# A change to a kernel

A Trainium2 kernel in raw Bass. Each change is traced through the code before it is run; then its result is given, and at the end why.

## The inputs

From the reference program:

~~~python
D_MODEL = 1024
BATCH = 1
SEQ = 256
DEPTH = 2
HEAD_DIM = 64
N_MIX_HEADS = 12
SWA_KV_HEADS = 3
SWA_WINDOW = 128
DIL_GROUPS = ((128, 1), (512, 4), (2048, 16))
DIL_HEADS = 4
MAX_DIL = 16
N_MEM = 256
MEM_HEADS = 4
BLOCK = 128
N_BUCKETS = 32
MAX_DISTANCE = 2048
D_FF = 3584
N_EXPERTS = 8
TOP_K = 2
EPS = 1e-5
NEG = -1e30
SWA_IN = N_MIX_HEADS * HEAD_DIM + 2 * SWA_KV_HEADS * HEAD_DIM + MEM_HEADS * HEAD_DIM
DIL_IN = len(DIL_GROUPS) * 3 * DIL_HEADS * HEAD_DIM + MEM_HEADS * HEAD_DIM
SWA_CAT = N_MIX_HEADS * HEAD_DIM + MEM_HEADS * HEAD_DIM
DIL_CAT = DIL_HEADS * HEAD_DIM + MEM_HEADS * HEAD_DIM
kernel_name = "hybrid_swa_sink_dilated_moe_trunk"
_drawn_inputs = setup_inputs
def setup_inputs(seed: int = 0) -> dict:
    key = jax.random.key(seed)
    ks = iter(jax.random.split(key, 32))
    f32 = jnp.float32
    n_even, n_odd = (DEPTH + 1) // 2, DEPTH // 2
    def nrm(shape, scale):
        return jax.random.normal(next(ks), shape, f32) * scale
    def gain(shape):
        return 1.0 + nrm(shape, 0.02)
    d = D_MODEL
    return {
        "x": nrm((BATCH, SEQ, d), 1.0),
        "mem": nrm((BATCH, N_MEM, d), 1.0),
        "rel_bias_table": nrm((N_BUCKETS, N_MIX_HEADS), 0.2),
        "mem_norm": gain((d,)),
        "norm_mix": gain((DEPTH, d)),
        "norm_ffn": gain((DEPTH, d)),
        "final_norm": gain((d,)),
        "swa_w_in": nrm((n_even, d, SWA_IN), d ** -0.5),
        "swa_sinks": nrm((n_even, N_MIX_HEADS), 0.5),
        "swa_w_mem_kv": nrm((n_even, d, 2 * MEM_HEADS * HEAD_DIM), d ** -0.5),
        "swa_w_out": nrm((n_even, SWA_CAT, d), SWA_CAT ** -0.5),
        "dil_w_in": nrm((n_odd, d, DIL_IN), d ** -0.5),
        "dil_w_mem_kv": nrm((n_odd, d, 2 * MEM_HEADS * HEAD_DIM), d ** -0.5),
        "dil_w_out": nrm((n_odd, DIL_CAT, d), DIL_CAT ** -0.5),
        "ffn_gate": nrm((n_even, d, D_FF), d ** -0.5),
        "ffn_up": nrm((n_even, d, D_FF), d ** -0.5),
        "ffn_down": nrm((n_even, D_FF, d), D_FF ** -0.5),
        "router": nrm((n_odd, d, N_EXPERTS), d ** -0.5),
        "moe_gate": nrm((n_odd, N_EXPERTS, d, D_FF), d ** -0.5),
        "moe_up": nrm((n_odd, N_EXPERTS, d, D_FF), d ** -0.5),
        "moe_down": nrm((n_odd, N_EXPERTS, D_FF, d), D_FF ** -0.5),
    }
def setup_inputs(seed=0):
    import zlib
    import numpy as np
    out = dict(_drawn_inputs(seed))
    spreads = {}
    factors = {'mem_norm': 6.672,
     'norm_mix': 5.164,
     'final_norm': 7.513,
     'swa_sinks': 6.37,
     'norm_ffn': 3.579}
    for name, (base, spread) in spreads.items():
        noise = np.random.default_rng([zlib.crc32(name.encode()), seed]).standard_normal(out[name].shape)
        drawn = base * np.exp(spread * noise) if base else spread * noise
        out[name] = __import__('jax').numpy.asarray(drawn.astype(out[name].dtype))
    for name, factor in factors.items():
        out[name] = (out[name] * factor).astype(out[name].dtype)
    return out
~~~

## The kernel

This version passes the check below. Parts that the changes do not touch are left out, as marked.

~~~python
from contextlib import ExitStack
import numpy as np
import concourse.bass as bass
from concourse import mybir
F32 = mybir.dt.float32
F32R = mybir.dt.float32r
I32 = mybir.dt.int32
ACT = mybir.ActivationFunctionType
ALU = mybir.AluOpType
AX = mybir.AxisListType
P = 128
D = 1024
SEQ = 256
TILES = SEQ // P
KT = D // P
DFF = 3584
FCH = 512
STEPS = DFF // FCH
FT = FCH // P
NE = 8
HD = 64
NH = 12
# ... lines 23 to 27 left out
RAW = 6
HIS = 4
LOS = 3
UNIT = 2048
SWA_IN = 1408
DIL_IN = 2560
HALF = P // 2
PAIRS = NE // 2
COLS = 2 * NE
RLEN = 3 * P
CHUNKS = (
# ... lines 39 to 44 left out
FFN_UNITS = STEPS * 6
PAIR_UNITS = 2 * FFN_UNITS
ROUNDS = PAIR_UNITS // RAW
def plan_units():
    first, n, ffn = [], 0, None
# ... lines 50 to 55 left out
FIRST, FFN0, MOE0 = plan_units()
C_SI, C_SO, C_DI, C_DO = 2, 5, 7, 12
# ... lines 58 to 98 left out
def by_units_in(w, width):
    e, _, cols = w.shape
# ... lines 101 to 110 left out
def wait(eng, sem, value):
    if not isinstance(value, int) or value > 0:
        eng.wait_ge(sem, value)
def free(ap, *dims):
    return bass.AP(ap.tensor, ap.offset, [list(ap.ap[0])] + [list(d) for d in dims])
def trunk(nc, x, mem, rel_bias_table, mem_norm, norm_mix, norm_ffn, final_norm, swa_w_in, swa_sinks,
# ... lines 117 to 128 left out
    with ctx:
        def sb(name, shape, dt=F32, scope=ctx):
            return scope.enter_context(nc.sbuf_tensor(name, shape, dt))
        def sem(name):
            return ctx.enter_context(nc.semaphore(name))
        raw = sb("raw", [P, RAW, UNIT])
        whi = sb("whi", [P, HIS, UNIT], F32R)
        wlo = sb("wlo", [P, LOS, UNIT], F32R)
        h = sb("h", [P, TILES, D])
# ... lines 138 to 147 stand in the diff
        yhi_b = sb("yhi_b", [P, D], F32R)
        ylo_b = sb("ylo_b", [P, D], F32R)
        mats = sb("mats", [P, 5 * P + 112])
        stats = sb("stats", [P, 272])
        ident, anti, before, ones, iota1 = (mats[:, i * P:(i + 1) * P] for i in range(5))
# ... lines 153 to 155 left out
        mem_gain = stats[:, 128:128 + KT]
        part_sum, part_mean = stats[:, 144:146], stats[:, 148:150]
        ssq, std, rstd = stats[:, 0:12], stats[:, 16:28], stats[:, 32:44]
        with ExitStack() as mix:
# ... lines 160 to 162 left out
            oraw = sb("oraw", [P, TILES, ITEMS, HD], scope=mix)
            sm = sb("sm", [P, 512], scope=mix)
        with ExitStack() as glu:
            thi = sb("thi", [P, FT, SEQ], F32R, scope=glu)
            tlo = sb("tlo", [P, FT, SEQ], F32R, scope=glu)
            silu = sb("silu", [P, TILES, FCH], scope=glu)
            act_h = sb("act_h", [P, TILES, FCH], scope=glu)
            nhi = sb("nhi", [P, TILES, D], F32R, scope=glu)
            nlo = sb("nlo", [P, TILES, D], F32R, scope=glu)
# ... lines 172 to 178 stand in the diff
            both_halves = sb("both_halves", [P, HALF], scope=glu)
            rt = sb("rt", [P, 728], scope=glu)
            rw = sb("rw", [P, KT, NE], scope=glu)
            pos = sb("pos", [P, TILES, COLS], scope=glu)
            comb = sb("comb", [P, TILES, COLS], scope=glu)
            jobs_i = sb("jobs_i", [1, 2 + COLS], I32, scope=glu)
        with ExitStack() as early:
            sb("under_proj", [P, TILES, DIL_IN], scope=early)
            onehot = [sb("onehot0", [33, RLEN], scope=early), sb("onehot1", [99, RLEN], scope=early)]
# ... lines 188 to 192 left out
        ps = ctx.enter_context(nc.psum_tensor("ps", [P, 8, 512], F32))
        x_in, ident_in, const_in, out_done = sem("x_in"), sem("ident_in"), sem("const_in"), sem("out_done")
        first_in, first_hi, first_lo = sem("first_in"), sem("first_hi"), sem("first_lo")
        mem_in = [sem("mem_in0"), sem("mem_in1")]
        onehot_in, table_in, sink_in, rw_in = sem("onehot_in"), sem("table_in"), sem("sink_in"), sem("rw_in")
        gain_in, x_gain_in = [sem("gain_in0"), sem("gain_in1")], sem("x_gain_in")
        mem_gain_in, mem_gain_turned, mem_gain_ready = (
            sem("mem_gain_in"), sem("mem_gain_turned"), sem("mem_gain_ready"))
        eps_set, warm_set = sem("eps_set"), sem("warm_set")
        raw_full = [sem(f"raw_full{i}") for i in range(RAW)]
        hi_ready, lo_ready, units_done = sem("hi_ready"), sem("lo_ready"), sem("units_done")
        table_one, rows_mm, rows_sb, rows_out, bias_in = (
            sem("table_one"), sem("rows_mm"), sem("rows_sb"), sem("rows_out"), sem("bias_in"))
        sq_done, std_done, rstd_done, hn_done = sem("sq_done"), sem("std_done"), sem("rstd_done"), sem("hn_done")
        tr_done, xhi_ready, xlo_ready = sem("tr_done"), sem("xhi_ready"), sem("xlo_ready")
        chunk_done, ev_act, ev_dve, y0_done = sem("chunk_done"), sem("ev_act"), sem("ev_dve"), sem("y0_done")
        qkT_done, qk_ready, s_done, nmr_done, nm_ready = (
            sem("qkT_done"), sem("qk_ready"), sem("s_done"), sem("nmr_done"), sem("nm_ready"))
        p_ready, pT_done, pT_ready, o_done, o_out = (
            sem("p_ready"), sem("pT_done"), sem("pT_ready"), sem("o_done"), sem("o_out"))
        fexp_in, fexp_out, cat_done, heads_mixed = (
            sem("fexp_in"), sem("fexp_out"), sem("cat_done"), sem("heads_mixed"))
        dve_chain = sem("dve_chain")
        g_done, silu_ready, act_ready, t_done, thi_ready, tlo_ready = (
            sem("g_done"), sem("silu_ready"), sem("act_ready"), sem("t_done"), sem("thi_ready"), sem("tlo_ready"))
        zero_set, ffn_added = sem("zero_set"), sem("ffn_added")
        xtf_ready, logit_done, top_in, top_exp, rank_in, rank_done, comb_ready, table_ready = (
# ... lines 220 to 227 stand in the diff
        up_turned, up_added = sem("up_turned"), sem("up_added")
        silu_b, act_b, thi_b, tlo_b = sem("silu_b"), sem("act_b"), sem("thi_b"), sem("tlo_b")
        pairs_ready, y_half = sem("pairs_ready"), sem("y_half")
        yhi_ready, ylo_ready, sc_done, h_added = sem("yhi_ready"), sem("ylo_ready"), sem("sc_done"), sem("h_added")
        part_sq, part_ms = sem("part_sq"), sem("part_ms")
# ... lines 233 to 239 left out
            items[0].append((1152 + m * HD, m * HD, 256 + m * HD))
            items[1].append((2304 + m * HD, m * HD, 256 + m * HD))
        def kv(layer, i, t, col):
            src = proj[:, t, col:col + HD] if i < NH else memkv[:, layer, t, col:col + HD]
# ... lines 244 to 250 stand in the diff
        def normed(k, t):
            return 2 * (k - 1) + t + 1
        def source_norm(c):
# ... lines 254 to 258 left out
        def uses(c, rounds):
# ... lines 260 to 263 left out
        def part(x3, half, t):
# ... lines 265 to 275 left out
        def small_folded(part):
            return ps[:, B_GB, (1 - part) * FT * HALF:(2 - part) * FT * HALF]
        def turned_half(bank, half):
            return ps[:, bank, :].rearrange("p (k t) -> p k t", k=FT)[:, :, half * HALF:(half + 1) * HALF]
        def turned_both(bank):
            return ps[:, bank, :].rearrange("p (k two t) -> p k t two", k=FT, two=2)
        def small_act():
            return small_h[:, 1, :].rearrange("p (k t) -> p k t", k=FT)
        def small_sums(part):
# ... lines 285 to 292 stand in the diff
            col = 768 - CHUNKS[C_SI + 1][3]
            return dst, free(ps[:, 4 + 2 * ((C_SI + 1) % 2) + t, col:col + 1], (HD, 3), (0, 2), (1, HD))
        def span(c):
            for k, (_, width, rows_, _) in enumerate(CHUNKS):
# ... lines 297 to 300 left out
        def _(sp):
            for t in range(TILES):
                sp.dma_start(memx[:, t, :], mem[0, t * P:(t + 1) * P, :]).then_inc(mem_in[t], 16)
            def load(c, rounds, src):
                wait(sp, lo_ready, c + RAW * rounds - RAW + 1)
                dst = raw[:, c % RAW, 0:span(c)].rearrange("p (k f) -> p k f", k=src.shape[-2])
                sp.dma_start(dst, src).then_inc(raw_full[c % RAW], 16)
# ... lines 308 to 369 left out
        def _(pool):
# ... lines 371 to 391 left out
            def load_bias(layer):
                b = bias_rows[layer]
                for n in range(3):
                    src = bass.AP(b.tensor, b.offset + 4 * n * RLEN, [[1, P], [RLEN, 4], [1, SEQ]])
                    pool.dma_start(bias[:, 4 * n:4 * n + 4, :], src).then_inc(bias_in, 16)
# ... lines 397 to 406 left out
        def _(act):
            act.dma_start(mats[:, 0:2 * P], index_mats[:, 0:2 * P]).then_inc(ident_in, 16)
            act.dma_start(gain_rows[:, :], gains[0].rearrange("(k p) -> k p", k=KT)).then_inc(mem_gain_in, 16)
            nxt = [0]
            preloads = [0]
            def cut(c, rounds):
                act.wait_ge(raw_full[c % RAW], 16 * uses(c, rounds))
                wait(act, units_done, c + RAW * rounds - HIS + 1)
                act.activation(whi[:, c % HIS, 0:span(c)], raw[:, c % RAW, 0:span(c)], ACT.Copy).then_inc(hi_ready, 1)
            def cut_upto(n):
                while nxt[0] < n:
                    cut(nxt[0], 0)
                    nxt[0] += 1
# ... lines 420 to 435 left out
            def xT_hi(op, t):
                if (op, t) == (T_FFN0, 0):
                    act.wait_ge(chunk_done, C_SO + 2)
                elif op == T_MIX1:
                    act.wait_ge(units_done, FFN0 + FFN_UNITS - 4)
                elif (op, t) != (T_MIX0, 0):
                    wait(act, units_done, XT_FREE[op])
                for b, half in token_banks(op, t):
                    act.wait_ge(tr_done, TR0[op] + b + 1)
                    act.activation(part(xhi, half, t), four(b), ACT.Copy).then_inc(xhi_ready, 1)
            def mem_hi(half):
                for t in range(TILES):
                    b = 2 * t + half
                    act.wait_ge(tr_done, TR0[T_MEM] + b + 1)
                    for j in range(4):
                        kt = 4 * half + j
# ... lines 452 to 463 left out
            def attention(layer):
                base = ITEMS * layer
                for n in range(ITEMS + 1):
                    if n < ITEMS and n % 2 == 0:
# ... lines 468 to 470 left out
                        act.activation(qk[:, pair % 2, :], ps[:, 0, :], ACT.Copy).then_inc(qk_ready, 1)
# ... lines 472 to 474 left out
                    if n >= 1:
                        i = n - 1
                        bank = score_bank(i)
# ... lines 478 to 493 left out
            def glu_thi(t, ev, unit, dst):
                act.wait_ge(t_done, ev + 1)
                wait(act, units_done, unit)
# ... lines 497 to 501 left out
            act.activation(mem_gain, ps[:, 4, 0:KT], ACT.Copy).then_inc(mem_gain_ready, 1)
# ... lines 503 to 524 left out
            act.wait_ge(units_done, FIRST[C_SI])
            xT_hi(T_MIX0, 0)
            for layer in range(2):
                act.wait_ge(rows_mm, layer + 1)
                act.activation(rows[:, layer, :], ps[0:NH, 4 + layer, 0:RLEN], ACT.Copy, scale=8.0).then_inc(rows_sb, 1)
# ... lines 530 to 594 left out
            def route_turned(t):
                for b, half in token_banks(T_ROUTE, t):
                    act.wait_ge(tr_done, TR0[T_ROUTE] + b + 1)
                    act.activation(part(xtf, half, t), four(b), ACT.Copy).then_inc(xtf_ready, 1)
            def n_hi(t):
                act.wait_ge(hn_done, normed(4, t))
                act.activation(nhi[:, t, :], hn[:, t, :], ACT.Copy).then_inc(nhi_ready, 1)
# ... lines 602 to 606 left out
            n_hi(1)
            preload(ACT.Exp)
            cut_upto(MOE0 + 2)
            cut_upto(MOE0 + 3)
# ... lines 611 to 621 stand in the diff
                act.activation(gate[:, :], ps[:, B_GATE, 0:2], ACT.Copy).then_inc(put_now, 1)
            def y_hi(odd, b):
                dst = (yhi, yhi_b)[odd]
                act.activation(dst[:, b * 512:(b + 1) * 512], ps[:, B_Y[odd][b], :], ACT.Copy, scale=gate[:, odd:odd + 1])\
                    .then_inc(yhi_ready, 1)
            def large_silu(pair, s, unit):
                act.wait_ge(units_done, unit)
                act.activation(silu[:, 0, :], ps[:, B_GA, :], ACT.Silu).then_inc(silu_a, 1)
            def large_thi(pair, s):
                act.wait_ge(turned_a, STEPS * pair + s + 1)
                act.activation(thi[:, :, 0:P], ps[:, B_GA, :].rearrange("p (k t) -> p k t", k=FT), ACT.Copy)\
                    .then_inc(thi_a, 1)
            def sums_of(part, unit):
                act.wait_ge(units_done, unit)
                act.activation(small_sums(part), four((B_UB, B_GB)[part]), ACT.Copy).then_inc(sums_out, 1)
            def small_silu(pair, s):
                act.wait_ge(folded, STEPS * pair + s + 1)
                act.activation(small_h[:, 0, :], small_folded(1), ACT.Silu).then_inc(silu_b, 1)
# ... lines 640 to 651 stand in the diff
                    for b in range(2):
                        y_hi(1, b)
                for i in range(3, 7):
                    cut(MOE0 + i, r)
                large_silu(pair, 0, pair_unit(pair, 3))
# ... lines 657 to 659 left out
                sums_of(0, pair_unit(pair, 5))
# ... lines 661 to 663 left out
                with act.Fori(1, STEPS) as s:
                    c, rs = MOE0 - 4, r + 2 * s
# ... lines 666 to 677 left out
                    for i in range(9, 11):
                        cut(c + i, rs)
                    sums_of(1, unit + 7)
                    for i in range(11, 13):
                        cut(c + i, rs)
                    large_thi(pair, s)
                    cut(c + 13, rs)
                cut(MOE0 + PAIR_UNITS - 2, r)
                small_silu(pair, STEPS - 1)
                if final:
                    small_thi(pair, STEPS - 1)
# ... lines 689 to 698 stand in the diff
            with act.Fori(0, middle) as k:
                experts(k + 1)
            experts(middle + 1, final=True)
            preload(ACT.Sqrt)
            act.wait_ge(units_done, pair_unit(middle + 1, PAIR_UNITS - 3))
            for b in range(2):
                y_hi(0, b)
            act.wait_ge(y_half, 1)
            y_hi(1, 0)
            act.wait_ge(units_done, pair_unit(middle + 1, PAIR_UNITS - 1))
# ... lines 709 to 721 left out
        def _(dve):
# ... lines 723 to 728 left out
            def cut(c, rounds):
                dve.wait_ge(hi_ready, c + RAW * rounds + 1)
                wait(dve, units_done, c + RAW * rounds - LOS + 1)
                n = span(c)
                dve.tensor_tensor(wlo[:, c % LOS, 0:n], raw[:, c % RAW, 0:n], whi[:, c % HIS, 0:n].bitcast(F32),
                                  ALU.subtract).then_inc(lo_ready, 1)
            def cut_upto(n):
                while nxt[0] < n:
                    cut(nxt[0], 0)
                    nxt[0] += 1
# ... lines 739 to 743 left out
            def gained(k, t, src, signal, value):
                dve.wait_ge(signal, value)
                wait_gain(k)
                dve.tensor_tensor(hn[:, t, :], src[:, t, :], gain[:, k % 2, :], ALU.mult).then_inc(hn_done, 1)
# ... lines 748 to 763 left out
            def mem_lo(half):
                dve.wait_ge(mem_gain_ready, 1)
                for t in range(TILES):
                    b = 2 * t + half
                    dve.wait_ge(xhi_ready, TILES * half + t + 1)
                    for j in range(4):
                        kt = 4 * half + j
                        cols = slice(t * P, (t + 1) * P)
# ... lines 772 to 775 left out
            def chunk_out(c, dst):
                k = source_norm(c)
                own = rstd[:, 2 * k + 1:2 * k + 2]
                cut_upto(FIRST[c] + CHUNKS[c][2] // 4 + 2)
                dve.wait_ge(rstd_done, 2 * k + 2)
                dve.wait_ge(units_done, FIRST[c] + CHUNKS[c][2] // 4)
                if c == C_SI + 1:
                    dve.tensor_scalar(*keys_twice(1), own, None, ALU.mult)
                dve.tensor_scalar(dst, ps[:, chunk_bank(c, 1), 0:CHUNKS[c][1]], own, None, ALU.mult).then_inc(ev_dve, 1)
            def chunk_add(c, t):
                cols = slice(CHUNKS[c][3], CHUNKS[c][3] + 512)
                if t == 0:
                    dve.wait_ge(chunk_done, c + 1)
                else:
                    dve.wait_ge(units_done, FIRST[c] + CHUNKS[c][2] // 4)
# ... lines 791 to 795 left out
            def attention(layer, factors, weights):
                base = ITEMS * layer
                for n in range(1, ITEMS + 3):
                    i = n - 1
                    if i < ITEMS:
                        dve.wait_ge(s_done, base + i + 1)
                        bank = score_bank(i)
# ... lines 803 to 845 left out
            def factors0():
# ... lines 847 to 854 left out
                dve.tensor_tensor(es, nm2, sink2, ALU.subtract).then_inc(fexp_in, 1)
# ... lines 856 to 892 left out
            def glu_tlo(t, ev, both):
                hi, lo = both
                dve.wait_ge(thi_ready, ev + 1)
                dve.tensor_tensor(lo, ps[:, B_G[t], :].rearrange("p (k t) -> p k t", k=FT), hi.bitcast(F32),
                                  ALU.subtract).then_inc(tlo_ready, 1)
            dve.memset(hn[:, 0, 0:SEQ], 0.0).then_inc(warm_set, 1)
# ... lines 899 to 902 left out
            for j in range(4):
# ... lines 904 to 907 left out
                cols = slice(j * 512, (j + 1) * 512)
                dve.tensor_tensor(wlo[:, 0, cols], raw[:, 0, cols], whi[:, 0, cols].bitcast(F32), ALU.subtract)\
                    .then_inc(first_lo if j < 3 else lo_ready, 1)
# ... lines 911 to 978 left out
            def ffn_add(t):
                if t == 0:
                    dve.wait_ge(y0_done, 1)
                else:
                    dve.wait_ge(units_done, FFN0 + FFN_UNITS)
# ... lines 984 to 1017 left out
            dve.tensor_tensor(both_halves[:, :], ident[:, 0:HALF], ident[:, HALF:P], ALU.add).then_inc(halves_set, 1)
# ... lines 1019 to 1032 left out
            own = free(rt[:, 0:1], (NE, 2), (1, NE), (0, NE))
# ... lines 1034 to 1042 left out
            dve.tensor_tensor(ex, l3, free(top, (1, 2), (0, NE)), ALU.subtract).then_inc(top_in, 1)
# ... lines 1044 to 1058 left out
            link(dve.tensor_tensor(less.rearrange("p (e f) -> p e f", f=NE), free(ordered[:, 0:1], (0, NE), (1, NE)),
                                   free(ordered[:, 0:1], (1, NE), (0, NE)), ALU.is_lt))
            link(dve.tensor_reduce(count_rank, less.rearrange("p (e f) -> p e f", f=NE), AX.X, ALU.add))
            link(dve.tensor_tensor(one3, free(count_rank[:, 0:1], (0, NE), (1, NE)),
                                   free(job_rank[:, 0:1], (1, NE), (0, NE)), ALU.is_equal))
# ... lines 1064 to 1072 stand in the diff
                link(dve.tensor_tensor(number, one3, free(expert_no[:, 0:1], (0, NE), (1, NE)), ALU.mult))
                link(dve.tensor_reduce(rt[:, 528:536], number, AX.X, ALU.add))
                dve.tensor_copy(jobs_i[0:1, 2:2 + NE], rt[0:1, 528:536])
                dve.tensor_copy(jobs_i[0:1, 2 + NE:2 + 2 * NE], rt[0:1, 528:536]).then_inc(table_ready, 1)
# ... lines 1077 to 1085 left out
            def rest_of_jobs():
                load_of_job, over, last_over = rt[:, 536:544], rt[:, 544:552], rt[:, 552:560]
                dve.tensor_tensor(pos[:, :, NE:COLS], pos[:, :, 0:NE], free(room[:, 0:1], (0, 2), (1, NE)), ALU.subtract)
                link(dve.tensor_tensor(load_of, one3, free(counts[:, 0:1], (0, NE), (1, NE)), ALU.mult))
# ... lines 1090 to 1093 left out
                dve.tensor_scalar(rt[:, 561:562], rt[:, 560:561], PAIRS - 2.0, None, ALU.add)
                link(dve.tensor_scalar(rt[:, 562:563], rt[:, 560:561], float(PAIRS), None, ALU.add))
                dve.tensor_copy(jobs_i[0:1, 0:2], rt[0:1, 561:563]).then_inc(pairs_ready, 1)
            def build_pick(pair):
# ... lines 1098 to 1110 stand in the diff
                    dve.wait_ge(yhi_ready, 4 * pair + 2 * odd + 1 + b)
                    dve.scalar_tensor_tensor(lo[:, b * 512:(b + 1) * 512], ps[:, B_Y[odd][b], :], gate[:, odd:odd + 1],
                                             hi[:, b * 512:(b + 1) * 512].bitcast(F32), ALU.mult, ALU.subtract)\
                        .then_inc(ylo_ready, 1)
            def add_scattered(pair):
                for n in range(4):
                    dve.wait_ge(sc_done, 4 * pair + 1 + n)
                    t, b = n // 2, n % 2
                    dve.tensor_tensor(h[:, t, b * 512:(b + 1) * 512], h[:, t, b * 512:(b + 1) * 512],
                                      ps[:, B_SC[n], :], ALU.add).then_inc(h_added, 1)
            def large_mul(pair, s):
                dve.wait_ge(silu_a, STEPS * pair + s + 1)
                dve.tensor_tensor(act_h[:, 0, :], ps[:, B_UA, :], silu[:, 0, :], ALU.mult).then_inc(act_a, 1)
            def large_tlo(pair, s):
                dve.wait_ge(thi_a, STEPS * pair + s + 1)
                dve.tensor_tensor(tlo[:, :, 0:P], ps[:, B_GA, :].rearrange("p (k t) -> p k t", k=FT),
                                  thi[:, :, 0:P].bitcast(F32), ALU.subtract).then_inc(tlo_a, 1)
            def small_up(pair, s):
                dve.wait_ge(up_turned, STEPS * pair + s + 1)
                dve.tensor_reduce(small_act(), turned_both(B_UB), mybir.AxisListType.X, ALU.add).then_inc(up_added, 1)
            def small_mul(pair, s):
                dve.wait_ge(silu_b, STEPS * pair + s + 1)
                dve.wait_ge(up_added, STEPS * pair + s + 1)
                dve.tensor_tensor(small_h[:, 1, :], small_h[:, 1, :], small_h[:, 0, :], ALU.mult)\
                    .then_inc(act_b, 1)
            def small_tlo(pair, s):
                dve.wait_ge(thi_b, STEPS * pair + s + 1)
                dve.tensor_tensor(small_t(1), small_act(), small_t(0).bitcast(F32), ALU.subtract).then_inc(tlo_b, 1)
            def experts(pair, first=False, final=False):
# ... lines 1140 to 1154 left out
                with dve.Fori(1, STEPS) as s:
                    c, rs = MOE0 - 4, r + 2 * s
# ... lines 1157 to 1176 left out
                if final:
                    small_mul(pair, STEPS - 1)
                    cut(MOE0 + PAIR_UNITS - 2, r)
                    small_tlo(pair, STEPS - 1)
                    cut(MOE0 + PAIR_UNITS - 1, r)
                else:
                    cut(MOE0 + PAIR_UNITS - 2, r)
                    small_mul(pair, STEPS - 1)
# ... lines 1185 to 1194 stand in the diff
            dve.wait_ge(pairs_ready, 1)
            middle = dve.value_load(jobs_i[0:1, 0:1], min_val=PAIRS - 2, max_val=2 * PAIRS - 2)
            with dve.Fori(0, middle) as k:
                experts(k + 1)
            experts(middle + 1, final=True)
            for odd in range(2):
                y_lo(middle + 1, odd)
            def add_half(b, t):
                cols = slice(b * 512, (b + 1) * 512)
                dve.wait_ge(sc_done, 4 * middle + 4 + 2 * b + t + 1)
                dve.tensor_tensor(h[:, t, cols], h[:, t, cols], ps[:, B_SC_LAST[2 * t + b], :], ALU.add).then_inc(h_added, 1)
# ... lines 1206 to 1215 left out
        def _(pe):
            def three(dst, ahi, alo, bhi, blo, start, stop):
                pe.matmul(dst, ahi, bhi, start=start, stop=False)
                pe.matmul(dst, ahi, blo, start=False, stop=False)
                return pe.matmul(dst, alo, bhi, start=False, stop=stop)
            def keep_warm(bank, n):
                for _ in range(n):
                    pe.matmul(ps[:, bank, 0:SEQ], ident, mats[:, 0:SEQ], start=True, stop=True)
            def transpose_x(op, t):
                turned = op in (T_CAT0, T_CAT1)
                for b, half in token_banks(op, t):
# ... lines 1227 to 1232 left out
                    for j in range(4):
                        kt = 4 * half + j
                        rows_ = memx if op == T_MEM else hn
                        dst, src = ps[:, b, j * P:(j + 1) * P], rows_[:, t, kt * P:(kt + 1) * P]
# ... lines 1237 to 1241 left out
            def chunk(c, op=None, between=None, by_tile=False, at=0, by_unit=False):
# ... lines 1243 to 1253 left out
                for step, (i, t) in enumerate(order):
                    u = FIRST[c] + i
                    if u > 0:
                        pe.wait_ge(lo_ready, u + 1)
# ... lines 1258 to 1263 left out
                    dst = ps[:, chunk_bank(c, t), 0:width]
                    for j in range(4):
                        kt = 4 * i + j
                        cols = slice(j * width, (j + 1) * width)
                        if u == 0 and j < 3:
                            pe.wait_ge(first_lo, j + 1)
                        elif u == 0:
                            pe.wait_ge(lo_ready, 1)
                        last = three(dst, xhi[:, kt, t * P:(t + 1) * P], xlo[:, kt, t * P:(t + 1) * P],
                                     whi[:, u % HIS, cols], wlo[:, u % LOS, cols], kt == 0, kt == 4 * n_units - 1)
                    if t == TILES - 1:
                        last.then_inc(units_done, 1)
# ... lines 1276 to 1279 left out
            def rest_of_chunk(c, first, end):
                width, u = CHUNKS[c][1], FIRST[c] + 1
                for j in range(first, end):
                    cols = slice(j * width, (j + 1) * width)
                    last = three(ps[:, chunk_bank(c, 1), 0:width], xhi[:, 4 + j, P:2 * P], xlo[:, 4 + j, P:2 * P],
                                 whi[:, u % HIS, cols], wlo[:, u % LOS, cols], False, j == 3)
                if end == 4:
                    last.then_inc(units_done, 1)
            def attention(layer):
                base = ITEMS * layer
                for n in range(ITEMS + 4):
# ... lines 1291 to 1308 left out
                    if 0 <= i < ITEMS and i % 2 == 0:
# ... lines 1310 to 1318 left out
                        for qb in range(TILES):
                            nk = w0 if qb == 0 else SEQ
                            for k in range(2):
                                half = slice(k * HD, (k + 1) * HD)
                                dst = ps[:, score_bank(i + k), qb * w0:qb * w0 + nk]
# ... lines 1324 to 1352 left out
            def in_tile(c, rounds, t, bank, half):
                for j in range(4):
                    kt = 4 * half + j
                    cols = slice(j * FCH, (j + 1) * FCH)
# ... lines 1357 to 1360 left out
            def unit_in(c, rounds, tiles, bank, half, first_tile_done=None):
                pe.wait_ge(lo_ready, c + RAW * rounds + 1)
                for t in range(tiles):
                    last = in_tile(c, rounds, t, bank, half)
                    if first_tile_done is not None and t == 0:
                        last.then_inc(first_tile_done, 1)
                last.then_inc(units_done, 1)
            def out_tile(c, t, half, final, both, begin=False):
                hi, lo = both
                for j in range(2):
                    ft = 2 * half + j
                    for b in range(2):
                        cols = slice(j * D + b * 512, j * D + b * 512 + 512)
# ... lines 1374 to 1376 left out
            def unit_out(c, rounds, operands, half, final=False, begin=False):
                pe.wait_ge(lo_ready, c + RAW * rounds + 1)
                for t, both in enumerate(operands):
                    last = out_tile(c, t, half, final, both, begin)
                last.then_inc(units_done, 1)
# ... lines 1382 to 1401 left out
            pe.transpose(ps[:, 4, 0:KT], gain_rows[:, :], ident[0:KT, 0:KT]).then_inc(mem_gain_turned, 1)
# ... lines 1403 to 1435 left out
            for t in range(TILES):
                for i in range(2):
                    pe.wait_ge(lo_ready, FFN0 + i + 1)
                    pe.wait_ge(xlo_ready, TR0[T_FFN0] + 2 * t + i + 1)
                    last = in_tile(FFN0 + i, 0, t, B_U, i)
                    if t == 1:
                        last.then_inc(units_done, 1)
# ... lines 1443 to 1459 left out
            for t in range(TILES):
                pe.wait_ge(tlo_ready, EV_MOE - 1 + t)
                for i in range(2):
                    u = FFN0 + FFN_UNITS - 2 + i
                    pe.wait_ge(lo_ready, u + 1)
                    last = out_tile(u, t, i, True, turned_last(t))
                    if t == 1:
                        last.then_inc(units_done, 1)
# ... lines 1468 to 1482 left out
            for t in range(TILES):
                for c in (C_DO, C_DO + 1):
                    u = FIRST[c]
                    pe.wait_ge(lo_ready, u + 1)
                    pe.wait_ge(xlo_ready, TR0[T_CAT1] + t + 1)
                    for kt in range(4):
                        cols = slice(kt * 512, (kt + 1) * 512)
# ... lines 1490 to 1492 left out
                    last.then_inc(chunk_done if t == 0 else units_done, 1)
# ... lines 1494 to 1496 left out
            for t in range(TILES):
# ... lines 1498 to 1501 left out
                for kt in range(KT):
                    if kt % 4 == 0:
                        pe.wait_ge(xtf_ready, 2 * t + kt // 4 + 1)
                    last = pe.matmul(ps[:, B_LG[t], 0:NE], xtf[:, kt, t * P:(t + 1) * P], rw[:, kt, :],
                                     start=kt == 0, stop=kt == KT - 1)
            last.then_inc(logit_done, 1)
            keep_warm(7, 5)
            pe.wait_ge(rank_in, 1)
            sel = [rt[:, 336 + NE * t:336 + NE * (t + 1)] for t in range(TILES)]
            pe.matmul(ps[:, B_RANK, 0:NE], before, sel[0], start=True, stop=True)
            pe.matmul(ps[:, B_RANK, NE:2 * NE], ones, sel[0], start=True, stop=False)
# ... lines 1513 to 1539 stand in the diff
                src = ((yhi, ylo), (yhi_b, ylo_b))[odd][lo]
                for t in range(TILES):
                    last = pe.matmul(ps[:, bank[2 * t + b], :], put[:, odd, t * P:(t + 1) * P],
                                     src[:, b * 512:(b + 1) * 512], start=start, stop=stop)
# ... lines 1544 to 1554 left out
            def scatter_last(pair):
                pe.wait_ge(yhi_ready, 4 * pair + 2)
                for b in range(2):
                    place(0, 0, b, B_SC_LAST, True, False)
                pe.wait_ge(ylo_ready, 4 * pair + 2)
                for b in range(2):
                    place(0, 1, b, B_SC_LAST, False, False)
                for b in range(2):
                    pe.wait_ge(yhi_ready, 4 * pair + 3 + b)
# ... lines 1564 to 1575 stand in the diff
                        last = pe.matmul(ps[0:HALF, bank, :], own, lo, start=False, stop=False)
                    else:
                        pe.matmul(ps[0:HALF, bank, :], own, lo, start=False, stop=False)
                        last = pe.matmul(ps[:, bank, :], both, hi, start=False, stop=True)
                last.then_inc(units_done, 1)
            def small_products(c, half, j, b, stop, begin=False):
                ft = 2 * half + j
                cols = slice(j * D + b * 512, j * D + b * 512 + 512)
# ... lines 1584 to 1589 left out
            def small_out(c, rounds, half, final=False, begin=False):
                pe.wait_ge(lo_ready, c + RAW * rounds + 1)
                for j in range(2):
                    for b in range(2):
                        last = small_products(c, half, j, b, final and half == 1 and j == 1, begin)
                last.then_inc(units_done, 1)
            def small_out_by_halves(c, rounds):
                for i in range(2):
                    pe.wait_ge(lo_ready, c + i + RAW * rounds + 1)
                    for b in range(2):
                        for j in range(2):
                            last = small_products(c + i, i, j, b, i == 1 and j == 1)
                        if b == 1:
                            last.then_inc(units_done, 1)
# ... lines 1604 to 1615 left out
            def large_t(pair, s):
                pe.wait_ge(act_a, STEPS * pair + s + 1)
                for j in range(FT):
                    last = pe.transpose(ps[:, B_GA, j * P:(j + 1) * P], act_h[:, 0, j * P:(j + 1) * P], ident)
                last.then_inc(turned_a, 1)
            def large_out(c, rounds, half, final=False, begin=False):
                unit_out(c, rounds, [(thi[:, :, 0:P], tlo[:, :, 0:P])], half, final, begin)
# ... lines 1623 to 1632 stand in the diff
                    small_in(MOE0 + 4 + i, r, B_UB, i)
                large_t(pair, 0)
                for i in range(2):
                    small_in(MOE0 + 6 + i, r, B_GB, i)
                if not first:
                    pe.wait_ge(h_added, 4 * pair)
                put_turned(pair)
                fold(pair, 0)
# ... lines 1641 to 1653 stand in the diff
                    if begin:
                        pe.wait_ge(put_now, 2 * pair + 2)
                    for i in range(2):
                        large_out(c + 8 + i, rs, i, begin=begin)
                    large_t(pair, s)
                    pe.wait_ge(tlo_b, STEPS * pair + s)
                    for i in range(2):
                        small_out(c + 10 + i, rs, i, begin=begin)
                    fold(pair, s)
                step(1, True)
# ... lines 1664 to 1685 stand in the diff
            with pe.Fori(0, middle) as k:
                experts(k + 1)
            experts(middle + 1, final=True)
            scatter_last(middle + 1)
# ... lines 1690 to 1710 left out
~~~

## The check

Each version is built for the chip and then run in the instruction-level simulator with its race detector on. The run must end, and the outputs must be finite and agree with the reference within bounds. A version can fail by a data race, a semaphore race, a deadlock, NaN or inf, wrong values, a read of memory that it has not written, or a refusal by the build. The simulator fills memory that was never written with NaN and refuses most reads of bytes that still belong to an earlier tile.

## Change 1, to the kernel above

~~~diff
--- before.py
+++ after.py
@@ -138,10 +138,11 @@
         hn = sb("hn", [P, TILES, D])
         with ExitStack() as attending:
             qk = sb("qk", [P, 2, 512], scope=attending)
-        xhi = sb("xhi", [P, KT, SEQ], F32R)
         with ExitStack() as attending:
+            sb("under_xhi", [P, KT, SEQ], scope=attending)
             probsT = sb("probsT", [P, 2, 512], scope=attending)
-        xlo = sb("xlo", [P, KT, SEQ], F32R)
+        xx = sb("xx", [P, 2, KT, SEQ], F32R)
+        xhi, xlo = xx[:, 0, :, :], xx[:, 1, :, :]
         gain = sb("gain", [P, 2, D])
         with ExitStack() as until_routing:
             memkv = sb("memkv", [P, 2, TILES, 512], scope=until_routing)
@@ -172,7 +173,6 @@
             yhi = sb("yhi", [P, D], F32R, scope=glu)
             ylo = sb("ylo", [P, D], F32R, scope=glu)
             zero = sb("zero", [P, 512], F32R, scope=glu)
-            pick = sb("pick", [P, TILES, 2, P], F32R, scope=glu)
             small_h = sb("small_h", [P, 2, FT * HALF], scope=glu)
             put = sb("put", [P, 2, SEQ], F32R, scope=glu)
             gate = sb("gate", [P, 2], scope=glu)
@@ -220,8 +220,8 @@
             sem("xtf_ready"), sem("logit_done"), sem("top_in"), sem("top_exp"), sem("rank_in"), sem("rank_done"),
             sem("comb_ready"), sem("table_ready"))
         nhi_ready, nlo_ready = sem("nhi_ready"), sem("nlo_ready")
-        pick_ready, gx_done, put_done, gxhi, gxlo, put_now = (
-            sem("pick_ready"), sem("gx_done"), sem("put_done"), sem("gxhi"), sem("gxlo"), sem("put_now"))
+        pick_ready, gx_done, put_done, gx_out, put_now = (
+            sem("pick_ready"), sem("gx_done"), sem("put_done"), sem("gx_out"), sem("put_now"))
         silu_a, act_a, turned_a, thi_a, tlo_a = (
             sem("silu_a"), sem("act_a"), sem("turned_a"), sem("thi_a"), sem("tlo_a"))
         halves_set, sums_out, folded = sem("halves_set"), sem("sums_out"), sem("folded")
@@ -244,7 +244,8 @@
             return src
         B_U, B_G, B_Y = (0, 1), (2, 3), ((4, 5), (6, 7))
         B_UA, B_GA, B_UB, B_GB = 0, 2, 1, 3
-        B_X, B_PUT, B_GATE, B_SC, B_SC_LAST = (0, 1, 2, 3), 4, 5, (4, 5, 6, 7), (0, 1, 2, 3)
+        B_X, B_X_FIRST = (0, 1, 2, 3, 0, 1, 2, 3), (0, 1, 2, 3, 4, 5, 6, 7)
+        B_PUT, B_GATE, B_SC, B_SC_LAST = 4, 5, (4, 5, 6, 7), (0, 1, 2, 3)
         B_LG, B_RANK = (4, 6), 5
         def score_bank(i):
             return (3, 5, 4)[i % 3]
@@ -285,8 +286,13 @@
             return (act_h, silu)[part][:, 1, :].rearrange("p (k t) -> p k t", k=FT)
         def pair_unit(pair, i):
             return MOE0 + PAIR_UNITS * pair + i + 1
-        def two(bank):
-            return ps[:, bank, :].rearrange("p (k t) -> p k t", k=2)
+        GX = 2 * P + 2 * HALF
+        gathered = free(xx[:, 0, 0, 0:1], (GX, KT), (1, GX))
+        LARGE_HI, LARGE_LO = slice(0, P), slice(P + 2 * HALF, GX)
+        SMALL_HI, SMALL_BOTH = slice(P, P + HALF), slice(P, P + 2 * HALF)
+        pick = free(xx[:, 1, KT // 2, 0:1], (P + 3 * HALF, TILES), (1, P + 3 * HALF))
+        def picks_of(t, odd):
+            return pick[:, t, HALF:HALF + P] if odd == 0 else pick[:, t, HALF + P:3 * HALF + P]
         K2 = SWA_IN
         def keys_twice(t):
             dst = free(proj[:, t, K2:K2 + 1], (2 * HD, 3), (HD, 2), (1, HD))
@@ -611,11 +617,10 @@
             act.wait_ge(top_in, 1)
             act.activation(rt[:, 160:176], rt[:, 160:176], ACT.Exp).then_inc(top_exp, 1)
             preload(ACT.Silu)
-            def gather_hi(pair):
-                for b in range(4):
-                    act.wait_ge(gx_done, 4 * pair + b + 1)
-                    act.activation(xhi[:, 2 * b:2 * b + 2, 0:P + HALF], two(B_X[b])[:, :, 0:P + HALF], ACT.Copy)\
-                        .then_inc(gxhi, 1)
+            def gather_out(pair, n, banks=B_X):
+                act.wait_ge(gx_done, 4 * pair + n + 1)
+                b = banks[2 * n]
+                act.activation(gathered[:, 2 * n:2 * n + 2, :], ps[:, b:b + 2, 0:GX], ACT.Copy).then_inc(gx_out, 1)
             def put_out(pair):
                 act.wait_ge(put_done, pair + 1)
                 act.activation(put[:, :, :].rearrange("p o t -> p (o t)"), ps[:, B_PUT, :], ACT.Copy).then_inc(put_now, 1)
@@ -640,12 +645,16 @@
             def small_thi(pair, s):
                 act.wait_ge(act_b, STEPS * pair + s + 1)
                 act.activation(small_t(0), small_act(), ACT.Copy).then_inc(thi_b, 1)
+            def next_rows(pair):
+                for n in range(1, 3):
+                    gather_out(pair + 1, n)
+                act.wait_ge(units_done, pair_unit(pair, PAIR_UNITS - 3))
+                for b in range(2):
+                    y_hi(0, b)
+                gather_out(pair + 1, 3)
             def experts(pair, first=False, final=False):
                 r = ROUNDS * pair
                 if not first:
-                    act.wait_ge(units_done, pair_unit(pair - 1, PAIR_UNITS - 3))
-                    for b in range(2):
-                        y_hi(0, b)
                     cut(MOE0 + 1, r)
                     cut(MOE0 + 2, r)
                     act.wait_ge(units_done, pair_unit(pair - 1, PAIR_UNITS - 1))
@@ -689,10 +698,12 @@
                     cut(MOE0 + PAIR_UNITS - 1, r)
                 else:
                     cut(MOE0 + PAIR_UNITS - 1, r)
+                    gather_out(pair + 1, 0)
                     small_thi(pair, STEPS - 1)
                     cut(MOE0 + PAIR_UNITS, r)
-                    gather_hi(pair + 1)
-            gather_hi(0)
+                    next_rows(pair)
+            for n in range(4):
+                gather_out(0, n, B_X_FIRST)
             experts(0, first=True)
             act.wait_ge(pairs_ready, 1)
             middle = act.value_load(jobs_i[0:1, 0:1], min_val=PAIRS - 2, max_val=2 * PAIRS - 2)
@@ -1064,9 +1075,10 @@
             link(dve.tensor_tensor(place, twice, free(rt[:, 368:369], (NE, 2), (0, NE), (1, NE)), ALU.mult))
             link(dve.tensor_reduce(pos[:, :, 0:NE], place, AX.X, ALU.add))
             def make_pick(t, col):
-                dve.tensor_scalar(pick[:, t, 0, :], iota1, pos[:, t, col(0)], None, ALU.is_equal).then_inc(pick_ready, 1)
-                dve.tensor_scalar(pick[:, t, 1, :].rearrange("p (r s) -> p r s", r=2), free(iota1[:, 0:1], (0, 2), (1, HALF)),
+                dve.tensor_scalar(pick[:, t, 0:HALF], iota1[:, 0:HALF], pos[:, t, col(1)], None, ALU.is_equal)
+                dve.tensor_scalar(picks_of(t, 1).rearrange("p (r s) -> p r s", r=2), free(iota1[:, 0:1], (0, 2), (1, HALF)),
                                   pos[:, t, col(1)], None, ALU.is_equal).then_inc(pick_ready, 1)
+                dve.tensor_scalar(picks_of(t, 0), iota1, pos[:, t, col(0)], None, ALU.is_equal).then_inc(pick_ready, 1)
             for t in range(TILES):
                 make_pick(t, lambda odd: slice(odd, odd + 1))
             def expert_numbers():
@@ -1098,13 +1110,6 @@
                 dve.wait_ge(put_done, pair)
                 for t in range(TILES):
                     make_pick(t, lambda odd: bass.ds(2 * pair + odd, 1))
-            def gather_lo(pair):
-                for b in range(4):
-                    dve.wait_ge(gxhi, 4 * pair + b + 1)
-                    k = slice(2 * b, 2 * b + 2)
-                    dve.tensor_tensor(xlo[:, k, 0:P], two(B_X[b])[:, :, 0:P], xhi[:, k, 0:P].bitcast(F32), ALU.subtract)
-                    dve.tensor_tensor(xhi[:, k, P + HALF:2 * P], two(B_X[b])[:, :, P + HALF:2 * P],
-                                      xhi[:, k, P:P + HALF].bitcast(F32), ALU.subtract).then_inc(gxlo, 1)
             def y_lo(pair, odd):
                 hi, lo = ((yhi, ylo), (yhi_b, ylo_b))[odd]
                 for b in range(2):
@@ -1185,10 +1190,7 @@
                     cut(MOE0 + PAIR_UNITS - 1, r)
                     small_tlo(pair, STEPS - 1)
                     cut(MOE0 + PAIR_UNITS, r)
-                    gather_lo(pair + 1)
             expert_numbers()
-            cut_upto(MOE0 + 2)
-            gather_lo(0)
             cut_upto(MOE0 + 3)
             combine_gates()
             experts(0, first=True)
@@ -1513,27 +1515,25 @@
             pe.matmul(ps[:, B_RANK, NE:2 * NE], before, sel[1], start=False, stop=True).then_inc(rank_done, 1)
             pe.matmul(ps[:, B_RANK + 2, 0:NE], ones, sel[0], start=True, stop=False)
             pe.matmul(ps[:, B_RANK + 2, 0:NE], ones, sel[1], start=False, stop=True).then_inc(rank_done, 1)
-            def gather(pair, first=False):
+            def gather(pair, kts, banks=B_X):
                 pe.wait_ge(pick_ready, 4 * pair + 4)
-                for kt in range(KT):
-                    dst = ps[:, B_X[kt // 2], kt % 2 * SEQ:(kt % 2 + 1) * SEQ]
-                    for n, (t, part) in enumerate([(t, part) for t in range(TILES) for part in (nhi, nlo)]):
-                        last = pe.matmul(dst, part[:, t, kt * P:(kt + 1) * P], pick[:, t, :, :], start=n == 0, stop=n == 3)
+                for kt in kts:
+                    for part, picks, dst in ((nhi, slice(HALF, 2 * P), slice(0, GX // 2)),
+                                             (nlo, slice(0, GX // 2), slice(GX // 2, GX))):
+                        for t in range(TILES):
+                            last = pe.matmul(ps[:, banks[kt], dst], part[:, t, kt * P:(kt + 1) * P], pick[:, t, picks],
+                                             start=t == 0, stop=t == 1)
                     if kt % 2 == 1:
                         last.then_inc(gx_done, 1)
-                    if kt == 1 and not first:
-                        pe.wait_ge(up_added, STEPS * pair)
-                    if kt == KT - 3 and not first:
-                        pe.wait_ge(act_b, STEPS * pair)
             def put_turned(pair):
                 for odd in range(2):
                     for t in range(TILES):
                         pe.transpose(ps[:, B_PUT, odd * SEQ + t * P:odd * SEQ + (t + 1) * P],
-                                     pick[:, t, odd, :].bitcast(F32), ident)
+                                     picks_of(t, odd).bitcast(F32), ident)
                 pe.wait_ge(comb_ready, 1)
                 for odd in range(2):
                     for t in range(TILES):
-                        last = pe.matmul(ps[:, B_GATE, odd:odd + 1], pick[:, t, odd, :].bitcast(F32),
+                        last = pe.matmul(ps[:, B_GATE, odd:odd + 1], picks_of(t, odd).bitcast(F32),
                                          comb[:, t, bass.ds(2 * pair + odd, 1)], start=t == 0, stop=t == 1)
                 last.then_inc(put_done, 1)
             def place(odd, lo, b, bank, start, stop):
@@ -1564,12 +1564,20 @@
                     place(1, 0, b, B_SC_LAST, False, False)
                     pe.wait_ge(ylo_ready, 4 * pair + 3 + b)
                     place(1, 1, b, B_SC_LAST, False, True)
+            def large_in(c, rounds, bank, half):
+                pe.wait_ge(lo_ready, c + RAW * rounds + 1)
+                for j in range(4):
+                    kt = 4 * half + j
+                    cols = slice(j * FCH, (j + 1) * FCH)
+                    last = three(ps[:, bank, :], gathered[:, kt, LARGE_HI], gathered[:, kt, LARGE_LO], whi[:, c % HIS, cols],
+                                 wlo[:, c % LOS, cols], kt == 0, kt == KT - 1)
+                last.then_inc(units_done, 1)
             def small_in(c, rounds, bank, half):
                 pe.wait_ge(lo_ready, c + RAW * rounds + 1)
                 for j in range(4):
                     kt = 4 * half + j
                     cols = slice(j * FCH, (j + 1) * FCH)
-                    both, own = xhi[:, kt, P:2 * P], xhi[:, kt, P:P + HALF]
+                    both, own = gathered[:, kt, SMALL_BOTH], gathered[:, kt, SMALL_HI]
                     hi, lo = whi[:, c % HIS, cols], wlo[:, c % LOS, cols]
                     if kt < KT - 1:
                         pe.matmul(ps[:, bank, :], both, hi, start=kt == 0, stop=False)
@@ -1623,10 +1631,10 @@
             def experts(pair, first=False, final=False):
                 r = ROUNDS * pair
                 for i in range(2):
-                    pe.wait_ge(gxlo, 4 * pair + 2 * i + 2)
-                    unit_in(MOE0 + i, r, 1, (B_UA,), i)
+                    pe.wait_ge(gx_out, 4 * pair + (3 + i if not first else 2 + 2 * i))
+                    large_in(MOE0 + i, r, B_UA, i)
                 for i in range(2):
-                    unit_in(MOE0 + 2 + i, r, 1, (B_GA,), i)
+                    large_in(MOE0 + 2 + i, r, B_GA, i)
                 if not first:
                     scatter(pair - 1)
                 for i in range(2):
@@ -1641,13 +1649,13 @@
                 def step(s, begin=False):
                     c, rs = MOE0 - 4, r + 2 * s
                     for i in range(2):
-                        unit_in(c + i, rs, 1, (B_UA,), i)
+                        large_in(c + i, rs, B_UA, i)
                     pe.wait_ge(up_added, STEPS * pair + s)
                     for i in range(2):
                         small_in(c + 2 + i, rs, B_UB, i)
                     pe.wait_ge(tlo_a, STEPS * pair + s)
                     for i in range(2):
-                        unit_in(c + 4 + i, rs, 1, (B_GA,), i)
+                        large_in(c + 4 + i, rs, B_GA, i)
                     pe.wait_ge(act_b, STEPS * pair + s)
                     for i in range(2):
                         small_in(c + 6 + i, rs, B_GB, i)
@@ -1664,22 +1672,31 @@
                 with pe.Fori(2, STEPS) as s:
                     step(s)
                 pe.wait_ge(tlo_a, STEPS * pair + STEPS)
-                for i in range(2):
-                    large_out(MOE0 + PAIR_UNITS - 4 + i, r, i, True)
                 if not final:
-                    gather(pair + 1)
+                    gather(pair + 1, (0,))
+                large_out(MOE0 + PAIR_UNITS - 4, r, 0, True)
+                if not final:
+                    pe.wait_ge(up_added, STEPS * pair + STEPS)
+                    gather(pair + 1, (1, 2))
+                large_out(MOE0 + PAIR_UNITS - 3, r, 1, True)
+                if not final:
+                    pe.wait_ge(act_b, STEPS * pair + STEPS)
+                    gather(pair + 1, (3,))
+                    pe.wait_ge(gx_out, 4 * pair + 4 + 1)
+                    gather(pair + 1, (4, 5))
                 pe.wait_ge(tlo_b, STEPS * pair + STEPS)
                 if final:
                     small_out_by_halves(MOE0 + PAIR_UNITS - 2, r)
                 else:
-                    for i in range(2):
-                        small_out(MOE0 + PAIR_UNITS - 2 + i, r, i, True)
+                    small_out(MOE0 + PAIR_UNITS - 2, r, 0, True)
+                    pe.wait_ge(gx_out, 4 * pair + 4 + 2)
+                    gather(pair + 1, (6, 7))
+                    small_out(MOE0 + PAIR_UNITS - 1, r, 1, True)
             pe.wait_ge(nlo_ready, 2)
             pe.wait_ge(zero_set, 2)
             pe.wait_ge(halves_set, 1)
             keep_warm(6, 2)
-            gather(0, first=True)
-            keep_warm(6, 1)
+            gather(0, range(KT), B_X_FIRST)
             experts(0, first=True)
             pe.wait_ge(pairs_ready, 1)
             middle = pe.value_load(jobs_i[0:1, 0:1], min_val=PAIRS - 2, max_val=2 * PAIRS - 2)
~~~

### Trace

1. Hunks in order.
- Allocation: `xhi` and `xlo` become views of `xx` [P,2,KT,SEQ]; `under_xhi` pads the `probsT` scope.
- glu: `pick` (2 KiB per partition) goes, so `small_h`, `put`, `gate`, `both_halves`, `rt`, `rw`, `pos`, `comb` and `jobs_i` move down 2 KiB.
- Semaphores: `gxhi` and `gxlo` become `gx_out`.
- Banks: `B_X` is 0..3 twice, `B_X_FIRST` is 0..7.
- Views: `gathered`, `pick` and `picks_of` lie inside `xx`.
- ACT: `gather_out` and `next_rows`; `y_hi(0, b)` moves to the end of the previous pair.
- DVE: three `make_pick` writes per tile; `gather_lo` goes.
- PE: `gather` by kt lists, `large_in`, new waits, and gathers between the last units.

2. Do the addresses still alias safely? Before, `qk` (4 KiB) lay under `xhi` and `probsT` under `xlo`. Now `qk` is freed at the base, `under_xhi` takes 8 KiB, `probsT` follows, and both are freed before the 16 KiB `xx`. So `probsT` is again under the first 4 KiB of `xlo`, and `gain` keeps its address.

3. Do the views fit? GX = 256+128 = 384. `gathered` covers elements 0..3071 of 4096. `pick` starts at 2048+4*256 = 3072 with two rows of 320, ending at 3712. They are disjoint and in bounds.

4. Is the column layout right? A pick row holds the small one-hot at 0:64, the large one at 64:192, and the small one twice at 192:320. `nhi` uses 64:256, so PSUM 0:128 is large hi and 128:192 is small hi. `nlo` uses 0:192, so 192:256 is small lo and 256:384 is large lo. That matches `LARGE_HI`, `LARGE_LO` (256:384), `SMALL_HI` and `SMALL_BOTH` (128:256). Each gathered element is one selected value, so hi equals the `nhi` row and lo the `nlo` row, the split that `three` needs. Unselected slots give zero.

5. Could two accumulation groups in one bank hurt each other? The `nhi` group runs t=0 start and t=1 stop before the `nlo` group starts on other columns. The Trainium skill's PSUM page says the clearing flag clears bits, not data, and the first group is already complete. No damage. 384 fp32 fits one bank.

6. Operands. `ps[:, b:b+2, 0:GX]` into `gathered[:, 2n:2n+2, :]` is [P,2,384] on both sides, ACT reading PSUM and writing SBUF; one instruction may read several banks. The outputs are F32R, so the matmul operands are produced as F32R. The transposes take `picks_of(...).bitcast(F32)`, 128 by 128. `picks_of(t, 1)` splits as 2 by 64, matching its input.

7. `pick_ready`: two increments per tile give 4 per pair, matching `4 * pair + 4`. The first write of each tile carries none, but the VectorE queue is strict FIFO and a later instruction of the same tile increments, so its write precedes that signal.

8. Is anyone still reading `xlo` when `make_pick` first writes at 3072? `pos` comes from `rank_done`, which PE raises after the C_DO matmuls, and matmuls complete in program order. The readers are finished. `gathered` is overwritten only after `gx_done`, raised later on PE than every `large_in` and `small_in` of the earlier pair. Rebuilt picks wait for `put_done`, which follows that pair's gather on PE.

9. First gather, banks 0..7. Banks 4 and 6 held logits, 5 and 7 ranks and counts. The picks depend on those values through DVE program order. `counts` is read again in `rest_of_jobs`; whether it lies in PSUM or SBUF is on left-out lines. `gather_out` n=0..3 reads bank pairs 0, 2, 4, 6. PE waits `gx_out` 2 then 4, covering kt 0..3 and 4..7; the second wait precedes any write to banks 4 to 7 by `put_turned`.

10. Steady gather, pair 0 to 1, STEPS 7. Bank 0 (kt 0): its reader `large_mul` signalled `act_a` 7, awaited by `large_t(pair, 6)`. Bank 1 (kt 1): `up_added` 7. Bank 2 (kt 2): `tlo_a` 7. Bank 3 (kt 3): `act_b` 7, which follows `silu_b`, the reader of `small_folded(1)`. Then `gx_out` 5 (n=0 has read banks 0,1) precedes kt 4,5, and 6 (n=1, banks 2,3) precedes kt 6,7. Each reuse is guarded.

11. Next pair: `gx_out` >= 4*1+3 = 7 before bank 0 is rewritten, so n=2 has read banks 0,1; then 8, so kt 6,7 are in SBUF and bank 2 is free. Data for kt 0..3 needed only 6. Sound.

12. Deadlock at the pair end? PAIR_UNITS is 84. ACT: cut 82, `small_silu`, cut 83 (units through 79), `gather_out` 0, `small_thi`, cut 84 (through 80), `gather_out` 1 and 2, wait through 81, `y_hi(0)`, `gather_out` 3. PE: kt 0, unit 80, `up_added`, kt 1,2, unit 81, `act_b`, kt 3, `gx_out` 5, kt 4,5, `tlo_b`, unit 82, `gx_out` 6, kt 6,7, unit 83. `gather_out` 0 needs unit 80 and `up_added` only. `act_b` needs `small_silu`, already issued, and DVE cut 82. `tlo_b` needs `small_thi`, before `gather_out` 1, and DVE cut 83, which needs unit 80. `gx_done` 8 needs unit 82 and `gx_out` 6, both reachable. No cycle.

13. Is the `up_added` wait, now ahead of unit 81, circular? `small_up` for step 6 lies on left-out DVE lines, but the cut printed after them, 82, needs only units through 79. Likely nothing there needs unit 81.

14. `y_hi(0)` moved: every non-final pair calls it in `next_rows`, and the final one keeps the explicit calls, so the `yhi_ready` counts stand. From pair 1 on, `yhi` was last read by the earlier scatter, long before on PE; `gate` changes only in the next `put_out`. Banks 4 and 5 are complete at unit 81, while PE writes 0 to 3, 6 and 7: no collision.

15. Removed `gather_lo`: its `gxhi` wait went with it, and `cut_upto(MOE0 + 3)` covers the dropped cut.

16. The 2 KiB shift: `rw` is loaded by DMA at an unseen time, and now starts near 49 KiB into the region shared with the mix scope. The sizes of lines 160 to 162 are left out, so an overlap is neither shown nor excluded. The body of `small_t` is left out too; if it lay in `xlo`, it would clash.

17. Weighing: the printed lines show no fault. The riskiest new access is kt 4,5 rewriting banks 0,1 under ACT's read, closed by `pe.wait_ge(gx_out, 4 * pair + 4 + 1)`. What remains is aliasing on unseen lines. The forecast is a pass.

Verdict before the run: it passes the check (chance of passing: 80 in 100).

### Result

The version passed the check. It also gave the right result on a Trainium2 chip.

## Why change 1 passed

A near version failed with a data race:

~~~text
RaceCondition: Single-core race (core 0)
WRITE(xx) without proper synchronization with prior op WRITE(xx) which is DVE instruction #420, but this WRITE is only synchronized with DVE instructions through #419.
Prior Instruction I-2797 : DVE TensorScalarPtr wait:S[dve_chain]>=31 out=[dt.float32r@xx_set+3072:[[4096, 128], [192, 2], [1, 128]]] in=[dt.float32@mats_set+512:[[752, 128], [0, 2], [0, 2], [1, 64]], dt.float32@pos_set+1:[[32, 128], [1, 1]]] op0=AluOpType.is_equal reverse0=False op1=AluOpType.bypass reverse1=False apply_transpose=False is_tensor_scalar_addr=False is_scalar_tensor_tensor=False is_tensor_tensor_scan=False negate_second_output=False  update:S[pick_ready]++1
[cut]
~~~

From that version to this one (the hunks that bear on the fault; 5 others are left out):

~~~diff
--- before.py
+++ after.py
@@ -1076,7 +1076,7 @@
             link(dve.tensor_reduce(pos[:, :, 0:NE], place, AX.X, ALU.add))
             def make_pick(t, col):
-                dve.tensor_scalar(free(pick[:, t, 0:1], (HALF + P, 2), (HALF, 2), (1, HALF)),
-                                  free(iota1[:, 0:1], (0, 2), (0, 2), (1, HALF)), pos[:, t, col(1)], None,
-                                  ALU.is_equal).then_inc(pick_ready, 1)
+                dve.tensor_scalar(pick[:, t, 0:HALF], iota1[:, 0:HALF], pos[:, t, col(1)], None, ALU.is_equal)
+                dve.tensor_scalar(picks_of(t, 1).rearrange("p (r s) -> p r s", r=2), free(iota1[:, 0:1], (0, 2), (1, HALF)),
+                                  pos[:, t, col(1)], None, ALU.is_equal).then_inc(pick_ready, 1)
                 dve.tensor_scalar(picks_of(t, 0), iota1, pos[:, t, col(0)], None, ALU.is_equal).then_inc(pick_ready, 1)
             for t in range(TILES):
~~~

The place most easily broken is `make_pick`, where three DVE instructions fill one pick row of 320 columns with no semaphore wait between them. The printed version writes 0:64 (`pick[:, t, 0:HALF]`), 192:320 (`picks_of(t, 1)`) and 64:192 (`picks_of(t, 0)`). The ranges are disjoint, so the order of the three writes is immaterial.

The near version filled both small copies with one instruction through `free(pick[:, t, 0:1], (HALF + P, 2), (HALF, 2), (1, HALF))`. Its message shows that output as `xx_set+3072:[[4096, 128], [192, 2], [1, 128]]`: columns 0:128 and 192:320. `picks_of(t, 0)` then writes 64:192, so 64:128 is written twice. The message says the later WRITE is synchronized only through DVE instruction #419, while the prior one is #420. It does not print the later instruction; it is likely the `picks_of(t, 0)` write for t = 0.

The deciding rule comes from the message: two overlapping writes on DVE need proper synchronization between them, even from the same engine. The Trainium skill's Vector engine page gives the measured hazard for same-engine read-after-write; for write-after-write it does not say, and no chip run of the near version is shown. In the kernel before the change the two `pick` slots, `pick[:, t, 0, :]` and `pick[:, t, 1, :]`, were separate, so nothing overlapped.

The trace in hindsight. The forecast was right. Step 4 decided it: its ranges 0:64, 64:192 and 192:320 are those of the three DVE writes and do not overlap, but the trace used them for the column layout and never asked whether unsynchronized DVE writes overlap. The unit counts of step 12, the 49 KiB of step 16 and the `gx_out` values 5, 6, 7 and 8 recount correctly. Step 7 took `its write precedes that signal` from FIFO order and the increment on a later DVE instruction of the same tile; the run accepted it. Steps 9, 13 and 16 rested on left-out lines: `counts`, the position of `small_up`, and `small_t` with the mix scope. The pass settles those doubts for the simulator, and the right chip result agrees.

To carry over. When several unsynchronized DVE instructions fill parts of one buffer, expand each destination pattern into column ranges and check that they are disjoint, above all where a multi-step pattern merges into longer runs.
